# A change to a kernel

A Trainium2 kernel in raw Bass. Each change is traced through the code before it is run; then its result is given, and at the end why.

## The inputs

From the reference program:

~~~python
D_MODEL = 1024
BATCH = 1
SEQ = 256
DEPTH = 2
DEC_BATCH = 8
DEC_SEQ = 4
PAST_LEN = 256
PAGE_SIZE = 128
HEAD_DIM = 64
N_HEADS_A = 8
N_KV_A = 2
N_IDX_HEADS = 4
D_IDX = 64
IDX_TOPK_MAX = 256
N_HEADS_B = 8
N_KV_B = 2
MOBA_BLOCK = 256
MOBA_TOPK_MAX = 3
N_GROUPS = 4
EXPERTS_PER_GROUP = 8
N_EXPERTS = N_GROUPS * EXPERTS_PER_GROUP
D_EXPERT = 256
TOPK_IN_GROUP = 2
MOE_ROW_BLOCK = 128
ROPE_THETA = 10000.0
RMS_EPS = 1e-6
Q_BLOCK_DSA = 128
Q_BLOCK_MOBA = 32
WIDTH_A = N_HEADS_A * HEAD_DIM
KV_WIDTH_A = N_KV_A * HEAD_DIM
WIDTH_B = N_HEADS_B * HEAD_DIM
KV_WIDTH_B = N_KV_B * HEAD_DIM
IN_SPLITS = (WIDTH_A, KV_WIDTH_A, KV_WIDTH_A, N_IDX_HEADS * D_IDX, D_IDX, N_IDX_HEADS,
             WIDTH_B, KV_WIDTH_B, KV_WIDTH_B, D_MODEL, D_MODEL)
D_IN = sum(IN_SPLITS)
kernel_name = 'dsa_moba_hier_moe_decoder_step'
~~~

The reference program's inputs, by name, type and shape:

~~~text
x_prompt: float32 [1, 256, 1024]
x_sample: float32 [8, 4, 1024]
c_prompt: float32 [1, 1024]
c_sample: float32 [8, 1024]
cache_k_a: float32 [2, 20, 128, 2, 64]
cache_v_a: float32 [2, 20, 128, 2, 64]
cache_idx_k: float32 [2, 20, 128, 64]
cache_k_b: float32 [2, 20, 128, 2, 64]
cache_v_b: float32 [2, 20, 128, 2, 64]
page_table: int32 [8, 2]
w_ada: float32 [2, 1024, 6144]
b_ada: float32 [2, 6144]
g_mix: float32 [2, 1024]
w_in: float32 [2, 1024, 3908]
w_proj_a: float32 [2, 512, 1024]
w_proj_b: float32 [2, 512, 1024]
w_out: float32 [2, 1024, 1024]
g_ffn: float32 [2, 1024]
w_router_group: float32 [2, 1024, 4]
b_router_group: float32 [2, 4]
w_router_expert: float32 [2, 1024, 32]
b_router_expert: float32 [2, 32]
w_exp_gate: float32 [2, 32, 1024, 256]
w_exp_up: float32 [2, 32, 1024, 256]
w_exp_down: float32 [2, 32, 256, 1024]
g_final: float32 [1024]
~~~

## The kernel

This version passes the check below. Parts that the changes do not touch are left out, as marked.

~~~python
from contextlib import ExitStack
import concourse.bass as bass
import numpy as np
from concourse import mybir
F32 = mybir.dt.float32
I32 = mybir.dt.int32
ALU = mybir.AluOpType
ACT = mybir.ActivationFunctionType
AX = mybir.AxisListType.X
D = 1024
DEPTH = 2
NP, NB, TS = 256, 8, 4
NS = NB * TS
T = NP + NS
PAGE, PAGES, POOL = 128, 2, 20
PAST = PAGE * PAGES
HD = 64
NH, NKV, GQ = 8, 2, 4
NIDX = 4
N_EXP, D_EXP, N_GRP = 32, 256, 4
KEEP_P, KEEP_S = 64, 65
EPS = 1e-6
SCALE = HD ** -0.5
OFF = -1.0e30
KD = D // 128
NCOND = 1 + NB
NMOD = 6 * KD
SH1, SC1, GT1, SH2, SC2, GT2 = (i * KD for i in range(6))
PAIR = 2048
RING = 12
PAIRS = 144
ROUNDS = PAIRS // RING
P_MOD0 = 0
P_QI, P_KW, P_KAB, P_V, P_QA, P_QB, P_GATE = 8, 9, 10, 11, 12, 14, 16
P_MOD1, P_MOD2 = 24, 32
P_PROJ, P_OUT, P_EXP = 40, 44, 48
TB = T // 3
SLOTS = 2 * T
BLK = 32
MAXBLK = T // BLK
SLOTP = SLOTS + BLK
SB = [(i * 128, min(128, SLOTS - i * 128)) for i in range((SLOTS + 127) // 128)]
C_ID, C_ROT, C_ONE, C_LOW, C_SUM, C_ROW = (i * 128 for i in range(6))
C_HEAD = 896
C_COS = C_HEAD + 4
C_SIN = C_COS + T
C_CB0 = C_SIN + T
C_CB1 = C_CB0 + 128
C_SM = C_CB1 + 256
C_REV = C_SM + T
C_END = C_REV + T
S_WR = 0
S_GM = S_WR + KD * 36
S_GF = S_GM + KD
S_BA = S_GF + KD
S_BR = S_BA + NMOD
S_END = S_BR + 36
CHUNKS = ["qi0", "qi1", "ki", "ka", "kb"] + [f"qa{i}" for i in range(4)] + [f"qb{i}" for i in range(4)]
UNITS = [("b", 0, 0), ("b", 0, 1), ("b", 1, 0), ("b", 1, 1), ("b", 2, 0),
         ("a", 0, 0), ("a", 0, 1), ("a", 1, 0), ("a", 1, 1), ("a", 2, 0)]
def turned(u):
    return 1 if UNITS[u][1] == 0 else 2
BETWEEN = [[f"g{n}"] for n in range(16)] + [["mod1"], ["mt1"], ["mod2"], [], ["mt2"], []]
GATHERS = [(k, hf) for hf in range(2) for k in range(KD)]
TURNS = (0, 1, 2, 3, 4, 5)
ROWS_AT = 4
NEXT_AT = 10
NEXT_EARLY = 2
# ... lines 69 to 88 left out
    jobs += [f"h{n}" for n in TURNS] + ["rank"]
    for i, (k, hf) in enumerate(GATHERS):
        if i == ROWS_AT:
            jobs += ["rows"]
        if i == NEXT_AT and l + 1 < DEPTH:
            jobs += ["next_t"]
        jobs += [f"x{k}.{hf}"]
    jobs += [f"bc{i}" for i in range(4)]
    return jobs
PLAN = [(l, name) for l in range(DEPTH) for name in plan(l)]
NBANK = 4
def stream(l):
    dense = [(l, pair) for pair in range(P_QI, P_EXP)]
    if l == 0:
        dense = [(l, P_MOD0 + k) for k in range(KD)] + dense
    if l + 1 < DEPTH:
        dense += [(l + 1, P_MOD0 + k) for k in range(KD)]
    return dense + [(l, P_EXP + j) for j in range(3 * N_EXP) if j not in APART]
EXTRA = 7
ROUND = RING // 3
LATE = 1 + 5 * ROUND
APART = range(3 * LATE, 3 * LATE + EXTRA)
STREAM = [entry for l in range(DEPTH) for entry in stream(l)]
AT = {entry: i for i, entry in enumerate(STREAM)}
SOFT = [5 if u[1] == 2 else 7 for u in UNITS]
EXPS = [2 if u[1] == 2 else 4 for u in UNITS]
IX = 68
R_HOT, R_GAP, R_SEL0, R_SEL, R_WTS, ROUTE = 23, 24, 38, 45, 60, 64
def soft_end(u):
    return sum(SOFT[:u + 1])
class Banks:
    def __init__(self, full, drained, psum):
        self.full, self.drained, self.psum = full, drained, psum
        self.place = {job: (i % NBANK, i // NBANK) for i, job in enumerate(PLAN)}
    def ap(self, l, name):
        return self.psum[self.place[l, name][0]][:, :]
    def wait_free(self, eng, l, name):
        b, i = self.place[l, name]
        eng.wait_ge(self.drained[b], i + 1)
    def wait_full(self, eng, l, name):
        b, i = self.place[l, name]
        eng.wait_ge(self.full[b], i + 1)
    def wait_drained(self, eng, l, name):
        b, i = self.place[l, name]
        eng.wait_ge(self.drained[b], i + 2)
    def filled(self, ins, l, name):
        ins.then_inc(self.full[self.place[l, name][0]], 1)
    def done(self, ins, l, name):
        ins.then_inc(self.drained[self.place[l, name][0]], 1)
class Signal:
    def __init__(self, sem, per, ahead=0):
        self.sem, self.ahead, self.n, self.l = sem, ahead, 0, 0
        self.per = per if isinstance(per, tuple) else (per,) * DEPTH
    def begin(self, l):
        assert l == 0 or self.n == self.per[l - 1], (self.sem.name, self.n)
        self.l, self.n = l, 0
    def up(self, ins):
        self.n += 1
        assert self.n <= self.per[self.l], (self.sem.name, self.n)
        ins.then_inc(self.sem, 1)
    def wait(self, eng, l, n=None):
        n = self.per[l] if n is None else n
        eng.wait_ge(self.sem, sum(self.per[:l]) + n + self.ahead)
    def wait_so_far(self, eng, l):
        assert l == self.l
        self.wait(eng, l, self.n)
def begin(l, *signals):
    for signal in signals:
        signal.begin(l)
def bc(ap, shape):
    return ap.to_broadcast(shape)
def decoder_trunk(nc, wstream, small, consts, pages, page_table, x_in, c_in, gfin,
                  y_out, ka_out, kb_out, ki_out, vp_out, vs_out):
    with ExitStack() as ctx:
        def sb(name, shape, dt=F32):
            return ctx.enter_context(nc.sbuf_tensor(name, shape, dt))
        def sem(name):
            return ctx.enter_context(nc.semaphore(name))
        ring = sb("ring", [128, RING, PAIR])
        x = sb("x", [128, KD, T])
        h = sb("h", [128, KD, T])
        mod = sb("mod", [128, NMOD, NCOND])
        gsc = sb("gsc", [128, 2, KD, NCOND])
        sc = sb("sc", [128, KD, 32])
        sm = sb("sm", [128, DEPTH, S_END])
        cs = sb("cs", [128, C_END])
        gf = sb("gf", [128, KD])
        rms = sb("rms", [128, T])
        wi = sb("wi", [128, 3, 4])
        wrow = sb("wrow", [128, 8])
        qpad_i = sb("qpad_i", [128, NB, 32])
        qpad = sb("qpad", [128, NB, 32])
        stat = sb("stat", [128, 4, GQ])
        top = sb("top", [128, 8])
        table = sb("table", [1, 2, N_EXP + 1], I32)
        ptab = sb("ptab", [1, NB * PAGES], I32)
        dest = sb("dest", [128, 16, 3])
        cnt = sb("cnt", [128, 4, N_EXP])
        mraw = sb("mraw", [128, 512])
        yb = sb("yb", [128, 256])
        within_slots = sb("within_slots", [128, MAXBLK])
        fold = sb("fold", [128, 32])
        seqs = sb("seqs", [NCOND, NS])
        zero = sb("zero", [1, 16], mybir.dt.bfloat16)
        work = sb("work", [128, 21024])
        def carve(at, *shape):
            n = int(np.prod(shape))
            a = work[:, at:at + n]
            if len(shape) == 2:
                return a.rearrange("p (a b) -> p a b", b=shape[1])
            if len(shape) == 3:
                return a.rearrange("p (a b c) -> p a b c", b=shape[1], c=shape[2])
            return a
        ka, kb, ki = (carve(19392 + i * T, T) for i in range(3))
        v = carve(20256, 3, 256)
        q = {c: carve(i * T, T) for i, c in enumerate(["qi0", "qi1"] + CHUNKS[5:])}
        q.update(ki=ki[:, :], ka=ka[:, :], kb=kb[:, :])
        gate = carve(2880, 16, T)
        yT = carve(7488, 8, T)
        pg = carve(9792, NB, 3, PAST)
        scores = [carve(15936 + i * 1024, 1024) for i in range(2)]
        probsT = carve(17984, 2, 512)
        probsN = carve(19008, 256)
        bias_a = [carve(19264, 128), carve(0, 256), carve(256, T)]
        idx = [carve(7488, 128), carve(7616, 256), carve(7872, T)]
# ... lines 214 to 224 left out
        drow = carve(4864, 4, T)
        slot = carve(4864 + 4 * T, N_EXP * MAXBLK)
        shift_s = carve(8352, KD, NB)
        rt = [carve(4864 + i * 128, 128) for i in range(10)]
# ... lines 229 to 241 left out
        P = [ctx.enter_context(nc.psum_tensor(f"ps{i}", [128, 512], F32)) for i in range(8)]
        pgu, pgut, py, pzs = P[4:]
# ... lines 244 to 271 left out
        sq = Signal(sem("sq"), 2 * KD, KD)
        ss = Signal(sem("ss"), 2, 1)
        mean = Signal(sem("mean"), 2)
        root = Signal(sem("root"), 2)
        sq_added = Signal(sem("sq_added"), KD - 2)
        norm1 = Signal(sem("norm1"), (4 + KD // 2, 4 + KD))
        norm2 = Signal(sem("norm2"), 3)
        shift = Signal(sem("shift"), 2)
        shift_kept = Signal(sem("shift_kept"), 1)
# ... lines 281 to 283 left out
        rms_kept = Signal(sem("rms_kept"), 1)
        sample_norm = Signal(sem("sample_norm"), 3)
        counted = Signal(sem("counted"), 1)
        next_done = Signal(sem("next_done"), (1, 0))
        next_kept = Signal(sem("next_kept"), (1, 0))
        normed = Signal(sem("normed"), (KD // 2, KD))
        xgain = Signal(sem("xgain"), 2 * KD)
        cosed = Signal(sem("cosed"), len(CHUNKS), 1)
        roped = Signal(sem("roped"), len(CHUNKS), 1)
        turned_in = Signal(sem("turned_in"), len(CHUNKS))
        padded = Signal(sem("padded"), 12)
        ix = Signal(sem("ix"), IX)
        soft = Signal(sem("soft"), sum(SOFT))
        exps = Signal(sem("exps"), sum(EXPS))
# ... lines 298 to 300 left out
        rexp = Signal(sem("rexp"), 2)
        padded_x = Signal(sem("padded_x"), 1)
        xmoe = Signal(sem("xmoe"), 1)
        sqs = Signal(sem("sqs"), 1)
# ... lines 305 to 308 left out
        def within(at):
            return nc.s_assert_within(at, 0, SLOTS, skip_runtime_bounds_check_because="blocks start inside the expert's slots")
# ... lines 311 to 314 left out
        def hold(eng, count):
            eng.reg_alu(count, count, 0, ALU.max)
        def diag(t, rows0, rows, at=0, width=16):
            base = t[rows0:rows0 + rows, 0, at:at + 1]
            return bass.AP(base.tensor, base.offset, [list(base.ap[0]), [64, NB // 2], [48, 2], [1, width]])
        def unit_keys(u):
            return [128, 256, T][UNITS[u][1]]
        def by_seq(ap, n):
            return ap.rearrange("p k (b t) -> p k b t", t=TS)
        @block.sync
        def _(sp):
# ... lines 326 to 328 left out
            def load_pages(of, w0, n, s):
                for b in range(NB):
                    for p in range(PAGES):
                        page = sp.value_load(ptab[0:1, b * PAGES + p:b * PAGES + p + 1], min_val=0, max_val=POOL - 1)
                        src = pages[bass.ds(page + of * POOL, 1), :, w0 * 128:(w0 + n) * 128]
                        sp.dma_start(pg[:, b, 0:n, p * PAGE:(p + 1) * PAGE],
                                     src.rearrange("o p (n k) -> p (o n) k", n=n)).then_inc(s, 16)
            def load_extra(of, j):
                sp.dma_start(extra[j], wstream[of * PAIRS + P_EXP + APART[j]]).then_inc(extra_w[j], 16)
# ... lines 338 to 341 left out
            for i, (l, pair) in enumerate(STREAM):
# ... lines 343 to 362 left out
                sp.dma_start(ring[:, i % RING, :], wstream[l * PAIRS + pair]).then_inc(w_in[i % RING], 16)
        @block.gpsimd
        def _(g):
            nc.gpsimd.memset(qpad_i[:, :, :], 0.0).then_inc(zeroed, 1)
            nc.gpsimd.memset(qpad[:, :, :], 0.0).then_inc(zeroed, 1)
            nc.gpsimd.memset(yb[:, :], 0.0).then_inc(zeroed, 1)
            nc.gpsimd.memset(zero[:, :], 0.0).then_inc(zeroed, 1)
            nc.gpsimd.iota(within_slots[:, :], [[BLK, MAXBLK]], base=0, channel_multiplier=1,
                           allow_small_or_imprecise_dtypes=True).then_inc(slots_made, 1)
            g.wait_ge(slots_made, 1)
            for i in range(1, 4):
                part = within_slots[i * BLK:(i + 1) * BLK, :]
                nc.gpsimd.tensor_scalar(part, part, -1.0 * i * BLK, None, ALU.add).then_inc(slots_made, 1)
                g.wait_ge(slots_made, i + 1)
            g.sem_inc(cosed.sem, 1)
            g.wait_ge(zeroed, 4)
            def step(signal, ins):
                signal.up(ins)
                signal.wait_so_far(g, l)
            seen = g.alloc_register("pool_blocks")
            g.reg_mov(seen, 0)
            for l in range(DEPTH):
                g.dma_start(sm[:, l, :], small[l]).then_inc(small_in, 16)
            g.wait_ge(start_in, 16 * 2)
            g.wait_ge(extra_in, 16 * 2)
            for l in range(DEPTH):
                begin(l, sq_added, cosed, padded, padded_x, sample_norm)
                for i, c in enumerate(CHUNKS):
                    banks.wait_drained(g, l, f"p.{c}")
                    if i >= 2:
                        roped.wait(g, l, i - 1)
                    else:
                        roped.wait(g, l, 0)
                    step(cosed, nc.gpsimd.tensor_tensor(ropecos[i % 2], q[c], cos, ALU.mult))
                    if c == "kb":
                        for n in range(NIDX):
                            k, p0 = n // 2, (n % 2) * HD
                            roped.wait(g, l, 2)
                            step(padded, nc.gpsimd.tensor_copy(
                                diag(qpad_i, p0, HD, n * TS, TS),
                                q[f"qi{k}"][p0:p0 + HD, NP:T].rearrange("p (c b t) -> p c b t", b=2, t=TS)))
                for br in "ba":
                    roped.wait(g, l)
                    if br == "a":
                        banks.wait_full(g, l, "s4.1")
                    hold(g, seen)
                    for j in range(GQ):
                        step(padded, nc.gpsimd.tensor_copy(
                            diag(qpad, 0, 128, j * TS, TS),
                            q[f"q{br}{j}"][:, NP:T].rearrange("p (c b t) -> p c b t", b=2, t=TS)))
                for m in range(1, KD - 1):
                    sq.wait(g, l, m + 1)
                    step(sq_added, nc.gpsimd.tensor_tensor(sq_sum, sqt[0] if m == 1 else sq_sum, sqt[m % 2], ALU.add))
                xmix.wait(g, l)
                step(padded_x, nc.gpsimd.memset(xsort[:, :, SLOTS:SLOTP], 0.0))
                banks.wait_drained(g, l, "mt1")
                step(sample_norm, nc.gpsimd.tensor_tensor(shift_s, mod[:, SH2:SH2 + KD, 1:NCOND],
                                                          bc(mod[:, SH2:SH2 + KD, 0:1], [128, KD, NB]), ALU.subtract))
                logits.wait(g, l)
                rms_kept.wait(g, l)
                step(sample_norm, nc.gpsimd.tensor_tensor(h[:, :, NP:T], h[:, :, NP:T], bc(rms[:, NP:T].unsqueeze(1), [128, KD, NS]), ALU.mult))
                hs = by_seq(h[:, :, NP:T], KD)
                step(sample_norm, nc.gpsimd.tensor_tensor(hs, hs, bc(shift_s.unsqueeze(3), [128, KD, NB, TS]), ALU.add))
                route.wait(g, l)
                for k in range(KD):
                    for hf in range(2):
                        banks.wait_drained(g, l, f"x{k}.{hf}")
                hold(g, seen)
                with g.Fori(0, N_EXP) as e:
                    first = g.value_load(table[0:1, 0, bass.ds(e, 1)], min_val=0, max_val=SLOTS)
                    nblk = g.value_load(table[0:1, 1, bass.ds(e, 1)], min_val=1, max_val=MAXBLK)
                    with g.Fori(0, nblk) as b:
                        n = g.snap(seen, min_val=0, max_val=200)
                        at = within(first + b * BLK)
                        g.wait_ge(gu_done, n + 1)
                        nc.gpsimd.tensor_copy(xs[:, :, :], xsort[:, :, bass.ds(at, BLK)]).then_inc(x_staged, 1)
                        g.wait_ge(x_staged, n + 1)
                        g.reg_add(seen, seen, 1)
        @block.tensor
        def _(pe):
# ... lines 443 to 452 left out
            def add_square(k):
                return mm(pgu[:, 0:T], ones, h[:, k, :], start=(k == 0), stop=(k == KD - 1))
            for k in range(KD):
                pe.wait_ge(sq.sem, k + 1)
                last = add_square(k)
            last.then_inc(ss.sem, 1)
# ... lines 459 to 462 left out
            for l in range(DEPTH):
                begin(l, ss, shift, logits, spread_rms, counted, next_done)
                def weights(pair, of=l):
                    i = AT[of, pair]
                    pe.wait_ge(w_in[i % RING], 16 * (i // RING + 1))
                    return ring[:, i % RING, :]
                def job(name):
                    assert PLAN[len(issued)] == (l, name), (PLAN[len(issued)], name)
                    issued.append(name)
                    banks.wait_free(pe, l, name)
                    return banks.ap(l, name)
                def dense(out, w, rhs, stride=128, k0=0, n=KD):
                    for k in range(n):
                        last = mm(out, w[:, (k0 + k) * stride:(k0 + k) * stride + 128], rhs(k),
                                  start=(k == 0), stop=(k == n - 1))
                    return last
                used_up = []
                def free_after(name):
                    used_up.append(name)
                def free_used():
                    while used_up:
                        banks.wait_full(pe, l, used_up.pop(0))
                        pe.sem_inc(w_free, 1)
                def filled(ins, name):
                    banks.filled(ins, l, name)
                    free_used()
                def squares(m, n0):
                    if m:
                        sq.wait(pe, l, n0 + m)
                        last = add_square(m - 1)
                        if m == KD:
                            ss.up(last)
                def modulation(r, of, name):
                    ps = job(name)
                    for k in range(KD):
                        w = weights((P_MOD0, P_MOD1, P_MOD2)[r] + k, of)
                        for c in range(4):
                            last = mm(ps[32 * c:32 * c + 32, :], sc[:, k, :], w[:, c * 512:(c + 1) * 512],
                                      start=(k == 0), stop=(k == KD - 1), skip_group_check=True)
                        if k < KD - 1:
                            last.then_inc(w_free, 1)
                    filled(last, name)
                    free_after(name)
                def next_modulation(part):
                    for k in part:
                        w = weights(P_MOD0 + k, l + 1)
                        for c in range(4):
                            last = mm(pzs[32 * c:32 * c + 32, :], sc[:, k, :], w[:, c * 512:(c + 1) * 512],
                                      start=(k == 0), stop=(k == KD - 1), skip_group_check=True)
                        if k < KD - 1:
                            last.then_inc(w_free, 1)
                        else:
                            next_done.up(last)
                            next_done.wait(pe, l)
                            pe.sem_inc(w_free, 1)
                def turn_modulation(raw, name):
                    ps = job(name)
                    if raw == "next":
                        next_kept.wait(pe, l)
                    else:
                        banks.wait_drained(pe, l, raw)
                    for j in range(4):
                        last = nc.tensor.transpose(ps[:, j * 128:(j + 1) * 128], mraw[:, j * 128:(j + 1) * 128], ident)
                    filled(last, name)
# ... lines 527 to 529 left out
                def project(c, w, t):
                    ps = job(f"p.{c}")
                    for k in range(KD):
                        if c == "qi0" and l:
                            normed.wait(pe, l, k + 1)
                        elif c == "qi0" and k % 2:
                            norm1.wait(pe, l, 4 + (k + 1) // 2)
                        elif c == "qi0":
                            normed.wait(pe, l, k // 2 + 1)
                        last = mm(ps[:, 0:T], w[:, t * 1024 + k * 128:t * 1024 + (k + 1) * 128], h[:, k, :],
                                  start=(k == 0), stop=(k == KD - 1))
                    filled(last, f"p.{c}")
                def sample_scores(ps, qp, new_keys, part, p0, n):
                    hold(pe, seen)
                    for new in (True, False):
                        for odd in range(2):
                            for c in range(4):
                                b = 2 * c + odd
                                rhs = new_keys[p0:p0 + n, NP:T] if new else pg[p0:p0 + n, b, part, :]
                                last = mm(ps[32 * c:32 * c + 32, PAST:T] if new else ps[32 * c:32 * c + 32, 0:PAST],
                                          qp[p0:p0 + n, b, :], rhs, start=(odd == 0), stop=(odd == 1), skip_group_check=True)
                    return last
# ... lines 552 to 588 left out
                ps = job("Ls")
                padded.wait(pe, l, 4)
                pe.wait_ge(pages1_in, (l + 1) * (16 * NB * PAGES))
                last = sample_scores(ps, qpad_i, ki, 2, 0, 128)
# ... lines 593 to 620 left out
                def between(names):
                    for name in names:
                        if name[0] == "g":
                            n = int(name[1:])
                            w = weights(P_GATE + n // 2)
                            ps = job(name)
                            filled(dense(ps[:, 0:T], w[:, (n % 2) * 1024:(n % 2) * 1024 + 1024], lambda k: h[:, k, :]), name)
                            if n % 2:
                                free_after(name)
                        else:
                            r = int(name[-1])
                            if name[:-1] == "mod":
                                modulation(r, l, name)
                            else:
                                turn_modulation(f"mod{r}", name)
                def score_jobs(u):
# ... lines 637 to 649 left out
                    else:
                        padded.wait(pe, l, 8 if br == "b" else 12)
                        if br == "a":
                            pe.wait_ge(pages2_in, (l + 1) * (16 * NB * PAGES))
# ... lines 654 to 722 left out
                for m in range(KD):
                    if m == 1:
                        shift_kept.wait(pe, l)
                        mm(py[0:TB, 160:196], bc(ident[0:NCOND, 0:1], [NCOND, TB]), shw, start=True, stop=True)
                        mm(py[0:TB - NS, 196:232], bc(ident[0:NCOND, 0:1], [NCOND, TB - NS]), shw, start=True, stop=True)
# ... lines 728 to 738 left out
                def route_logits(k):
                    xgain.wait(pe, l, 2 * (k + 1))
                    for tb in range(3):
                        last = mm(py[0:TB, tb * 36:(tb + 1) * 36], h[:, k, tb * TB:(tb + 1) * TB],
                                  sm[:, l, S_WR + k * 36:S_WR + (k + 1) * 36], start=(k == 0 and tb == 0), stop=(k == KD - 1),
                                  skip_group_check=True)
                    if k == KD - 1:
                        logits.up(last)
                for m in range(KD):
# ... lines 748 to 754 left out
                    if m:
                        route_logits(m - 1)
                sq_added.wait(pe, l)
                for tb in range(3):
                    mm(pgut[0:TB, tb:tb + 1], sq_sum[:, tb * TB:(tb + 1) * TB], ones[:, 0:1], start=(tb == 0), stop=False,
                       skip_group_check=True)
                sq.wait(pe, l, KD)
                for tb in range(3):
                    last = mm(pgut[0:TB, tb:tb + 1], sqt[1][:, tb * TB:(tb + 1) * TB], ones[:, 0:1], start=False, stop=True,
# ... lines 764 to 768 left out
                def turn_h(n):
                    ps = job(f"h{n}")
                    tb, k0 = n // 2, 4 * (n % 2)
                    for i in range(4):
                        last = nc.tensor.transpose(ps[0:TB, i * 128:(i + 1) * 128], h[:, k0 + i, tb * TB:(tb + 1) * TB], ident)
                    filled(last, f"h{n}")
# ... lines 775 to 780 left out
                spread_rms.up(last)
                sample_norm.wait(pe, l)
                for n in TURNS[4:]:
                    turn_h(n)
# ... lines 785 to 828 left out
                def clear():
                    for i in range(4):
                        banks.wait_drained(pe, l, f"bc{i}")
                    for z in zbanks:
                        last = mm(z[:, :], bc(zero[:, 0:1], [1, 128]), bc(zero[:, 0:1], [1, 512]), start=True, stop=False, skip_group_check=True)
                    last.then_inc(cleared, 1)
                    pe.wait_ge(cleared, l + 1)
                def expert_weight(e, i, rounds=0):
                    j = 3 * e + i
                    if j in APART:
                        pe.wait_ge(extra_w[APART.index(j)], 16 * (l + 1))
                        return extra[APART.index(j)]
                    at = AT[l, P_EXP + j]
                    pe.wait_ge(w_in[at % RING], rounds * 16 + 16 * (at // RING + 1))
                    return ring[:, at % RING, :]
                def combine(n, last_one=False):
                    pe.wait_ge(y_kept, n + 1)
                    pe.wait_ge(comb_ready, n + 1)
                    for i in range(2):
                        for c in range(4):
                            mm(zbanks[c][:, i * NP:(i + 1) * NP], yb[32 * c:32 * c + 32, i * 128:(i + 1) * 128],
                               comb[32 * c:32 * c + 32, 0:NP], start=False, stop=last_one, skip_group_check=True)
                    for c in range(4):
                        last = mm(pzs[32 * c:32 * c + 32, 0:256], comb[32 * c:32 * c + 32, NP:T], yb[32 * c:32 * c + 32, :],
                                  start=False, stop=last_one, skip_group_check=True)
                    last.then_inc(combined, 1)
                def down(n, e, rounds=0):
                    w = expert_weight(e, 2, rounds)
                    pe.wait_ge(hdn_ready, n + 1)
                    for f in range(2):
                        for c in range(4):
                            last = mm(py[32 * c:32 * c + 32, 0:256], hdn[:, f, :], w[:, f * D + c * 256:f * D + (c + 1) * 256],
                                      start=(f == 0), stop=(f == 1), skip_group_check=True)
                    last.then_inc(y_done, 1)
                def up(ws):
                    n = pe.snap(seen, min_val=0, max_val=200)
                    pe.wait_ge(x_staged, n + 1)
                    for k in range(KD):
                        c = k % 4
                        last = mm(pgu[32 * c:32 * c + 32, :], xs[:, k, :], ws[k // 4][:, c * 512:(c + 1) * 512],
                                  start=(k < 4), stop=(k >= 4), skip_group_check=True)
                    last.then_inc(gu_done, 1)
                    return n
                def turn(n):
                    pe.wait_ge(gu_kept, n + 1)
                    for i in range(4):
                        last = mm(pgut[:, i * BLK:(i + 1) * BLK], gu[:, i * 128:(i + 1) * 128], fold[:, :], start=True, stop=True)
                    last.then_inc(gut_done, 1)
                def turn_and_combine(n):
                    turn(n)
                    combine(n)
                    pe.reg_add(seen, seen, 1)
                def look_ahead(next_blocks):
                    pe.reg_mov(blocks, blocks_ahead)
                    pe.reg_mov(blocks_ahead, pe.value_load(next_blocks, min_val=1, max_val=MAXBLK))
                    return pe.snap(blocks, min_val=1, max_val=MAXBLK)
                def first_expert(next_blocks):
# ... lines 886 to 891 left out
                    pe.reg_add(seen, seen, 1)
                    with pe.If(more > 1):
                        with pe.Fori(1, more) as b:
                            n = up(ws)
                            down(n, 0)
                            turn_and_combine(n)
                    pe.wait_ge(gu_done, pe.snap(seen, min_val=0, max_val=200) + 1)
                    pe.sem_inc(w_free, 2)
                def expert(e, next_blocks, rounds=0):
                    ws = [expert_weight(e, i, rounds) for i in range(2)]
                    hold(pe, seen)
                    n = up(ws)
                    more = look_ahead(next_blocks)
                    down(n, e - 1, rounds)
                    with pe.If(more > 1):
                        with pe.Fori(1, more) as b:
                            turn_and_combine(pe.snap(seen, min_val=0, max_val=200))
                            down(up(ws), e, rounds)
                    held = [j for j in range(3 * e - 1, 3 * e + 2) if j not in APART]
                    if held:
                        pe.wait_ge(y_done, pe.snap(seen, min_val=1, max_val=200))
                        pe.sem_inc(w_free, len(held))
                    turn_and_combine(pe.snap(seen, min_val=0, max_val=200))
                ahead = pe.value_load(table[0:1, 1, 0:1], min_val=1, max_val=MAXBLK)
                pe.reg_mov(blocks_ahead, ahead)
                first_expert(table[0:1, 1, 1:2])
                with pe.Fori(0, (LATE - 1) // ROUND) as er:
                    for j in range(ROUND):
                        expert(1 + j, table[0:1, 1, bass.ds(er * ROUND + j + 2, 1)], er)
                for e in range(LATE, N_EXP):
                    expert(e, table[0:1, 1, e + 1:e + 2])
                total = pe.snap(seen, min_val=1, max_val=200)
                down(total, N_EXP - 1)
                pe.wait_ge(y_done, total)
                pe.sem_inc(w_free, 1)
                combine(total, True)
                pe.wait_ge(zs_kept, l + 1)
                for i in range(2):
                    last = nc.tensor.transpose(pgut[:, i * 128:(i + 1) * 128], gu[:, i * 128:(i + 1) * 128], ident)
                last.then_inc(zs_turned, 1)
                for m in range(KD):
                    sq.wait(pe, l, KD + m + 1)
                    mm(pgu[:, 0:NP], ones, squared[:, m, 0:NP], start=(m == 0), stop=(m == KD - 1))
                sqs.wait(pe, l)
                for m in range(KD):
                    last = mm(pgu[:, NP:T], ones, squared[:, m, NP:T], start=(m == 0), stop=(m == KD - 1))
                ss.up(last)
            assert len(issued) == len(PLAN)
        @block.scalar
        def _(a):
            act = nc.scalar.activation
            a.dma_start(gf[:, :], gfin).then_inc(extra_in, 16)
            a.dma_start(ptab[:, :], page_table).then_inc(extra_in, 16)
            a.wait_ge(zeroed, 4)
            a.wait_ge(cond_in, 16)
            act(sc[:, :, :], sc[:, :, :], ACT.Silu).then_inc(silu_c, 1)
            a.wait_ge(start_in, 16 * 2)
            for k in range(KD):
                act(h[:, k, :], x[:, k, :], ACT.Square).then_inc(sq.sem, 1)
            seen = a.alloc_register("act_blocks")
            a.reg_mov(seen, 0)
            for l in range(DEPTH):
                def copy_out(name, out, src):
                    banks.wait_full(a, l, name)
                    banks.done(act(out, src, ACT.Copy), l, name)
                def square_root(which, ap):
                    mean.wait(a, l, which + 1)
                    root.up(act(ap, ap, ACT.Sqrt))
                def between(names):
                    for name in names:
                        if name[0] == "g":
                            banks.wait_full(a, l, name)
                            banks.done(act(gate[:, int(name[1:]), :], banks.ap(l, name)[:, 0:T], ACT.Sigmoid), l, name)
                        elif name[:3] == "mod":
                            copy_out(name, mraw[:, :], banks.ap(l, name))
                begin(l, root, exps, rexp, sq, normed, sqs, shift_kept, rms_kept, next_kept)
                square_root(0, rms[:, :])
                if l == 0:
                    between(["mod0"])
                    norm1.wait(a, l, 4)
                    for k in range(0, KD, 2):
                        normed.up(act(h[:, k, 0:NP], h[:, k, 0:NP], ACT.Identity, scale=gsc[:, 0, k, 0:1], bias=mod[:, SH1 + k, 0:1]))
                else:
                    for k in range(KD):
                        norm1.wait(a, l, 4 + k + 1)
                        normed.up(act(h[:, k, 0:NP], h[:, k, 0:NP], ACT.Identity, bias=mod[:, SH1 + k, 0:1]))
                def raw(c):
                    i = CHUNKS.index(c)
                    ps = banks.ap(l, f"p.{c}")
                    banks.wait_full(a, l, f"p.{c}")
                    act(q[c], ps[:, 0:T], ACT.Copy)
                    if i >= 3:
                        roped.wait(a, l, i - 2)
                    for p0 in range(0, 128, HD):
                        act(swapped[i % 3][p0:p0 + 32, :], ps[p0 + 32:p0 + 64, 0:T], ACT.Copy, scale=-1.0)
                        ins = act(swapped[i % 3][p0 + 32:p0 + 64, :], ps[p0:p0 + 32, 0:T], ACT.Copy)
                    banks.done(ins, l, f"p.{c}")
                raw("qi0")
# ... lines 990 to 1013 left out
                for i in range(len(UNITS) + 1):
# ... lines 1015 to 1024 left out
                    if i < len(UNITS):
# ... lines 1026 to 1029 left out
                        for j in range(n):
                            exps.up(act(s[:, j, :], s[:, j, :], ACT.Exp, bias=stat[:, 1, j:j + 1], accum_out=stat[:, 2, j:j + 1]))
                    between(BETWEEN[2 * i + 1])
                    if i:
# ... lines 1034 to 1052 left out
                for k in range(KD):
                    xmix.wait(a, l, k + 1)
                    if k > 1:
                        sq_added.wait(a, l, max(1, k - 2))
                    sq.up(act(sqt[k % 2], x[:, k, :], ACT.Square))
                square_root(1, dest[0:TB, 15, :])
# ... lines 1059 to 1067 left out
                ex = rt[2][0:TB, 0:12]
                rexp.up(act(ex, rt[1][0:TB, 0:12], ACT.Exp))
                route.wait(a, l, R_GAP)
                rexp.up(act(dest[0:TB, 6, :], dest[0:TB, 5, :], ACT.Exp))
                if l + 1 < DEPTH:
                    next_done.wait(a, l)
                    next_kept.up(act(mraw[:, :], pzs[:, :], ACT.Copy))
                for k, hf in GATHERS:
                    banks.wait_full(a, l, f"x{k}.{hf}")
# ... lines 1077 to 1082 left out
                hold(a, seen)
                with a.Fori(0, N_EXP) as e:
                    nblk = a.value_load(table[0:1, 1, bass.ds(e, 1)], min_val=1, max_val=MAXBLK)
                    with a.Fori(0, nblk) as b:
                        n = a.snap(seen, min_val=0, max_val=200)
                        a.wait_ge(gu_done, n + 2)
# ... lines 1089 to 1095 left out
                for k in range(KD):
                    zp.wait(a, l, k + 1)
                    sq.up(act(squared[:, k, 0:NP], x[:, k, 0:NP], ACT.Square))
                xmoe.wait(a, l)
                sqs.up(act(squared[:, :, NP:T], x[:, :, NP:T], ACT.Square))
                a.wait_ge(rows_out, (l + 1) * (16 * 5))
            a.wait_ge(final, 1)
            act(rms[:, :], rms[:, :], ACT.Sqrt).then_inc(final_rt, 1)
            for k in range(0, KD, 4):
                a.wait_ge(final, 2 + k + 4)
# ... lines 1106 to 1108 left out
        @block.vector
        def _(d):
            V = nc.vector
            d.sem_inc(roped.sem, 1)
            d.sem_inc(y_kept, 1)
            d.sem_inc(comb_ready, 1)
            d.wait_ge(start_in, 16 * 2)
            d.wait_ge(extra_in, 16 * 2)
            V.tensor_reduce(fold[:, :], ident.rearrange("p (c s) -> p s c", c=4), AX, ALU.add).then_inc(fold_made, 1)
            V.tensor_copy(seqs[:, :].rearrange("p (b t) -> p b t", t=TS),
                          bc(ident[0:NCOND, 1:NCOND].unsqueeze(2), [NCOND, NB, TS])).then_inc(seqs_made, 1)
            seen = d.alloc_register("dve_blocks")
            d.reg_mov(seen, 0)
            for l in range(DEPTH):
                begin(l, mods, mean, norm2, roped, turned_in, ix, soft, merged, xgain, xmix, route, xmoe, xtmp, xtmp4, zp, shifted)
                if l == 0:
                    begin(l, norm1)
                def scales():
                    ss.wait(d, l, 0)
                    mean.up(V.tensor_scalar(rms[:, :], pgu[:, 0:T], 1.0 / D, EPS, ALU.mult, ALU.add))
                    root.wait(d, l, 1)
                    norm1.up(V.reciprocal(rms[:, :], rms[:, :]))
                    norm1.wait_so_far(d, l)
                hs = by_seq(h[:, :, NP:T], KD)
                hs_shape = [128, KD, NB, TS]
                def add_bias(r, of, name):
                    shape = [128, 4, 4, NCOND]
                    banks.wait_full(d, l, name)
                    banks.done(V.tensor_tensor(
                        mod[:, r * 16:(r + 1) * 16, :].rearrange("p (c j) n -> p c j n", c=4),
                        banks.ap(l, name).rearrange("p (j c n) -> p c j n", j=4, c=4)[:, :, :, 0:NCOND],
                        bc(sm[:, of, S_BA + r * 16:S_BA + (r + 1) * 16].rearrange("p (c j) -> p c j", c=4).unsqueeze(3), shape),
                        ALU.add), l, name)
                    banks.wait_drained(d, l, name)
                def gain(which, of, g0, s0):
                    mods.up(V.scalar_tensor_tensor(gsc[:, which, :, :], mod[:, s0:s0 + KD, :], 1.0,
                                                   bc(sm[:, of, g0:g0 + KD].unsqueeze(2), [128, KD, NCOND]), ALU.add, ALU.mult))
                    mods.wait_so_far(d, l)
                scales()
                if l == 0:
                    norm1.up(V.tensor_tensor(h[:, :, :], x[:, :, :], bc(rms[:, :].unsqueeze(1), [128, KD, T]), ALU.mult))
                    d.wait_ge(small_in, DEPTH * 16)
                    add_bias(0, 0, "mt0")
                    gain(0, 0, S_GM, SC1)
                    norm1.wait_so_far(d, l)
                    norm1.up(V.tensor_tensor(hs, hs, bc(gsc[:, 0, :, 1:NCOND].unsqueeze(3), hs_shape), ALU.mult))
                else:
                    norm1.up(V.tensor_tensor(h[:, :, NP:T], h[:, :, NP:T], bc(rms[:, NP:T].unsqueeze(1), [128, KD, NS]), ALU.mult))
                norm1.wait_so_far(d, l)
                norm1.up(V.tensor_tensor(hs, hs, bc(mod[:, SH1:SH1 + KD, 1:NCOND].unsqueeze(3), hs_shape), ALU.add))
                if l == 0:
                    for k in range(1, KD, 2):
                        norm1.up(V.tensor_scalar(h[:, k, 0:NP], h[:, k, 0:NP], gsc[:, 0, k, 0:1], mod[:, SH1 + k, 0:1], ALU.mult, ALU.add))
                else:
                    for k in range(KD):
                        norm1.up(V.scalar_tensor_tensor(h[:, k, 0:NP], x[:, k, 0:NP], gsc[:, 0, k, 0:1], rms[:, 0:NP], ALU.mult, ALU.mult))
                def rope(c):
                    i = roped.n
                    banks.wait_drained(d, l, f"p.{c}")
                    rot = swapped[i % 3]
                    turned_in.up(V.tensor_tensor(rot, rot, sin, ALU.mult))
                    turned_in.wait_so_far(d, l)
                    cosed.wait(d, l, i + 1)
                    roped.up(V.tensor_tensor(q[c], ropecos[i % 2], rot, ALU.add))
                def step(ins):
                    ix.up(ins)
                    ix.wait_so_far(d, l)
                def select():
                    for tb in range(3):
# ... lines 1178 to 1185 left out
                        if tb == 2:
                            step(V.max(top[:, :], seen_keys))
                            step(V.scalar_tensor_tensor(b, seen_keys, top[:, 0:1], cs[:, C_REV:C_REV + T], ALU.is_ge, ALU.mult))
                            step(V.tensor_reduce(top[:, 0:1], b, AX, ALU.max))
                            step(V.tensor_scalar(b, b, top[:, 0:1], None, ALU.is_equal))
                            step(V.tensor_tensor(seen_keys, seen_keys, idx[tb], ALU.is_equal))
                            step(V.tensor_tensor(b, seen_keys, b, ALU.subtract))
# ... lines 1193 to 1222 left out
                for u, (br, tb, pair) in enumerate(UNITS):
# ... lines 1224 to 1242 left out
                    if br == "b":
                        for _ in range(3):
                            next(selection, None)
                    exps.wait(d, l, sum(EXPS[:u + 1]))
                    soft.up(V.reciprocal(stat[:, 3, 0:n], stat[:, 2, 0:n]))
                    soft.wait_so_far(d, l)
# ... lines 1249 to 1268 left out
                def add_gated(name, m, gt, signal):
                    ps = banks.ap(l, name)
                    banks.wait_full(d, l, name)
                    if m:
                        signal.wait_so_far(d, l)
                    xtmp.up(V.tensor_tensor(tmp4, ps[:, NP:T].rearrange("p (b t) -> p b t", t=TS),
                                            bc(mod[:, gt + m, 1:NCOND].unsqueeze(2), [128, NB, TS]), ALU.mult))
                    banks.done(V.scalar_tensor_tensor(x[:, m, 0:NP], ps[:, 0:NP], mod[:, gt + m, 0:1], x[:, m, 0:NP],
                                                      ALU.mult, ALU.add), l, name)
                    xtmp.wait_so_far(d, l)
                    signal.up(V.tensor_tensor(x[:, m, NP:T], x[:, m, NP:T], rms[:, 0:NS], ALU.add))
# ... lines 1280 to 1287 left out
                def r(ins):
                    route.up(ins)
                    route.wait_so_far(d, l)
                def trio(i):
                    return dest[0:TB, i, :]
                def spread(ap, n):
                    return bc(ap.unsqueeze(2), [TB, 3, n])
                def first_best(vals, best, out, n, tmp):
                    r(V.tensor_reduce(best, vals, AX, ALU.max))
                    r(V.tensor_tensor(tmp, vals, spread(best, n), ALU.subtract))
                    r(V.scalar_tensor_tensor(out, tmp, 0.0, bc(cs[0:TB, C_REV:C_REV + n].unsqueeze(1), [TB, 3, n]),
                                             ALU.is_ge, ALU.mult))
                    r(V.tensor_reduce(trio(4), out, AX, ALU.max))
                    r(V.tensor_tensor(out, out, spread(trio(4), n), ALU.is_equal))
# ... lines 1302 to 1305 left out
                mean.up(V.tensor_scalar(trio(15), pgut[0:TB, 0:3], 1.0 / D, EPS, ALU.mult, ALU.add))
                root.wait(d, l, 2)
                norm2.up(V.reciprocal(trio(15), trio(15)))
                norm2.wait_so_far(d, l)
# ... lines 1310 to 1361 left out
                r(V.tensor_copy(table[:, 1, N_EXP:N_EXP + 1], cs[0:1, C_ONE:C_ONE + 1]))
                rexp.wait(d, l, 1)
                r(V.tensor_reduce(trio(3), e4, AX, ALU.add))
                rexp.wait(d, l)
                r(V.scalar_tensor_tensor(trio(3), trio(6), 1.0, trio(3), ALU.add, ALU.mult))
                r(V.reciprocal(trio(7), trio(3)))
# ... lines 1368 to 1427 left out
            ss.wait(d, DEPTH, 0)
            V.tensor_scalar(rms[:, :], pgu[:, 0:T], 1.0 / D, EPS, ALU.mult, ALU.add).then_inc(final, 1)
            d.wait_ge(final_rt, 1)
            V.reciprocal(rms[:, :], rms[:, :]).then_inc(final, 1)
            d.wait_ge(final, 2)
            for k in range(KD):
                V.scalar_tensor_tensor(h[:, k, :], x[:, k, :], gf[:, k:k + 1], rms[:, :], ALU.mult, ALU.mult).then_inc(final, 1)
def constants():
    c = np.zeros((128, C_END), np.float32)
# ... lines 1437 to 1450 left out
    pos = np.concatenate([np.arange(NP), PAST + np.tile(np.arange(TS), NB)]).astype(np.float32)
# ... lines 1452 to 1463 left out
def kernel(x_prompt, x_sample, c_prompt, c_sample, cache_k_a, cache_v_a, cache_idx_k, cache_k_b, cache_v_b,
# ... lines 1465 to 1468 left out
    def arr(a):
        return np.asarray(a)
    def cols(w):
        return w.reshape(-1, 128, w.shape[-1]).transpose(1, 0, 2)
# ... lines 1473 to 1478 left out
    QA, KA, VA, QI, KI, WI, QB, KB, VB, GA, GB = (slice(at[i], at[i + 1]) for i in range(11))
    heads = [np.concatenate([np.arange(64 * j, 64 * j + 64), np.arange(64 * (j + 4), 64 * (j + 4) + 64)]) for j in range(4)]
    def put(l, pair, t, w):
        w = cols(w)
        ws[l, pair, :, t * 1024:t * 1024 + w.shape[1] * w.shape[2]] = w.reshape(128, -1)
    for l in range(DEPTH):
        for r, pair in enumerate((P_MOD0, P_MOD1, P_MOD2)):
# ... lines 1486 to 1519 left out
    def keys_across(a):
        return arr(a).reshape(DEPTH * POOL, PAGE, -1).transpose(0, 2, 1)
# ... lines 1522 to 1531 left out
    i = {n: nc.dram_tensor(n, a.shape, mybir.dt.from_np(a.dtype), kind="ExternalInput").ap() for n, a in ins.items()}
    o = {n: nc.dram_tensor("out_" + n, s, F32, kind="ExternalOutput").ap() for n, s in outs.items()}
# ... lines 1534 to 1538 left out
    def rows(a):
        return a.transpose(0, 2, 1)
    def prompt(a):
        return np.ascontiguousarray(a[:, :NP]).reshape(DEPTH, 1, NP, -1)
    def sample(a):
        return np.ascontiguousarray(a[:, NP:]).reshape(DEPTH, NB, TS, -1)
    vv = np.concatenate([g["vp"].reshape(DEPTH, NP, 256), g["vs"]], axis=1)
    parts = [rows(g["ka"]), vv[..., :128], rows(g["kb"]), vv[..., 128:], rows(g["ki"])]
    def by_head(a, i):
        return a.reshape(a.shape[:3] + (NKV, HD)) if i < 4 else a
# ... lines 1549 to 1551 left out
~~~

## The check

Each version is built for the chip and then run in the instruction-level simulator with its race detector on. The run must end, and the outputs must be finite and agree with the reference within bounds. A version can fail by a data race, a semaphore race, a deadlock, NaN or inf, wrong values, a read of memory that it has not written, or a refusal by the build. The simulator fills memory that was never written with NaN and refuses most reads of bytes that still belong to an earlier tile. The race detector takes semaphore waits and drains, with what follows from them, as order. Queue order serves between TensorE's matmuls and transposes, except in the row-tile case below; on another engine it does not order a compute instruction's write after an earlier compute instruction's read, whatever the distance. It also counts as data races, when nothing orders them, two engines on one PSUM bank and 32-partition quadrant, reads included; two matmuls from different row tiles of one tiling mode into one bank and quadrant; and two Pool instructions in which different Q7 cores both read or both write the same 16 partitions, the cores being counted from each operand's start partition. A wait on an engine's compute instruction covers its earlier compute instructions. Most reads of SBUF or PSUM bytes last written under another tensor's name are refused, padding included.

## Change 1, to the kernel above

~~~diff
--- before.py
+++ after.py
@@ -189,6 +189,7 @@
         within_slots = sb("within_slots", [128, MAXBLK])
         fold = sb("fold", [128, 32])
         seqs = sb("seqs", [NCOND, NS])
+        zz=sb("zz",[128,1])
         zero = sb("zero", [1, 16], mybir.dt.bfloat16)
         work = sb("work", [128, 21024])
         def carve(at, *shape):
@@ -386,7 +387,9 @@
             g.wait_ge(start_in, 16 * 2)
             g.wait_ge(extra_in, 16 * 2)
             for l in range(DEPTH):
-                begin(l, sq_added, cosed, padded, padded_x, sample_norm)
+                begin(l, root, sq_added, cosed, padded, padded_x, sample_norm)
+                mean.wait(g, l, 1)
+                root.up(nc.gpsimd.tensor_scalar(rms[:, :], rms[:, :], -0.5, None, ALU.pow))
                 for i, c in enumerate(CHUNKS):
                     banks.wait_drained(g, l, f"p.{c}")
                     if i >= 2:
@@ -964,8 +967,7 @@
                             banks.done(act(gate[:, int(name[1:]), :], banks.ap(l, name)[:, 0:T], ACT.Sigmoid), l, name)
                         elif name[:3] == "mod":
                             copy_out(name, mraw[:, :], banks.ap(l, name))
-                begin(l, root, exps, rexp, sq, normed, sqs, shift_kept, rms_kept, next_kept)
-                square_root(0, rms[:, :])
+                begin(l, exps, rexp, sq, normed, sqs, shift_kept, rms_kept, next_kept)
                 if l == 0:
                     between(["mod0"])
                     norm1.wait(a, l, 4)
@@ -1127,7 +1129,7 @@
                     ss.wait(d, l, 0)
                     mean.up(V.tensor_scalar(rms[:, :], pgu[:, 0:T], 1.0 / D, EPS, ALU.mult, ALU.add))
                     root.wait(d, l, 1)
-                    norm1.up(V.reciprocal(rms[:, :], rms[:, :]))
+                    norm1.up(V.tensor_copy(zz[:,0:1], rms[:, 0:1]))
                     norm1.wait_so_far(d, l)
                 hs = by_seq(h[:, :, NP:T], KD)
                 hs_shape = [128, KD, NB, TS]
~~~

### Trace

1. The hunks, in order.
 - Allocation: adds SBUF `zz`, [128,1] F32, 4 bytes per partition.
 - Pool: adds `root` to `begin`, a wait on `mean`, and an in-place `pow` of -0.5 on `rms` that raises `root`.
 - Scalar: drops `root` from `begin` and drops `square_root(0, rms[:, :])`, which carried `mean.wait(a, l, 1)` and one `root.up`.
 - Vector: `V.reciprocal(rms, rms)` becomes `V.tensor_copy(zz[:,0:1], rms[:, 0:1])`, which still raises `norm1`.

2. Space for `zz`. The printed `sb` tensors include ring 98304, work 84096, x and h 18432, cs 9744 and sm 3104. With mod 1728, gsc 576, sc 1024, rms 1152, the two qpads 2048, mraw 2048, yb 1024 and the small ones 1564, the total is 224844 bytes. The Trainium skill's SBUF page gives 224 KiB active, 229376 bytes. It also names a 16 KiB descriptor scratch, but the passing kernel already exceeds 212992, so that reserve cannot be what bounds this build. The 4 new bytes leave 4528 below the active size. Allocations in omitted lines cannot be added up, and growth is one word.

3. Operands of the new Pool instruction. `rms` is SBUF F32 on input and output, same partitions, so the GpSimd ban on PSUM is not touched. The Trainium skill does not say how `pow` behaves on Pool. Arithmetically, (mean + EPS)^-0.5 equals the former square root then reciprocal.

4. Is `rms` ordered between engines? Vector writes it with `mean.up(V.tensor_scalar(rms[:, :], pgu[:, 0:T], ...))`. Pool executes `mean.wait(g, l, 1)`: value 1 in layer 0, and 2 + 1 = 3 in layer 1. Vector then has `root.wait(d, l, 1)`: 1 in layer 0, 3 in layer 1, followed by the copy and the multiplies. Write, rewrite and read are chained. `zz` is written by this copy and read nowhere. Its second write in layer 1 follows `norm1.wait_so_far` of layer 0 on the same engine.

5. Could the hardware waits form a cycle? In layer 0, Pool reaches the new wait after `start_in` and `extra_in`. Vector reaches `mean.up` after `ss`, which the tensor engine raises from Scalar's initial squares. None of these needs Pool's pow. In layer 1, Pool comes from its expert loop, and Vector's `mean.up` needs the layer's closing `ss.up`. Pool's own work for that is finished when its loop ends. No cycle appears.

6. The host-side counters of `Signal` need the same care, since `root` is now raised from two block functions. `root = Signal(sem("root"), 2)` gives `per = (2, 2)`. The contract is `assert l == 0 or self.n == self.per[l - 1], (self.sem.name, self.n)` in `begin`, after which `self.l, self.n = l, 0`.

7. Run the Pool function by hand. It is printed without an omission from its first `memset` to its last `reg_add`.
 - l = 0: `begin(0, root, ...)` takes the `l == 0` branch and sets `root.n = 0`. The new `root.up(...)` makes `root.n = 1`, and `1 <= 2` holds.
 - The rest of layer 0 raises `cosed`, `padded`, `sq_added`, `padded_x` and `sample_norm`, never `root`. The other `root.up` is inside `square_root` in the Scalar function: `square_root(1, dest[0:TB, 15, :])`.
 - l = 1: `begin(1, root, ...)` evaluates `self.n == self.per[0]`, that is 1 == 2, which is false.

8. Could Scalar's raise arrive between the two trips? Pool's program and Scalar's are each one Python function with its own `for l in range(DEPTH)`. The Pool loop goes from trip 0 to trip 1 without returning, so Scalar's function cannot supply the second count in between. If Scalar's function ran first, its counts would be wiped by Pool's `begin(0, root)`, which zeroes `n`. Either order reaches trip 1 with `n = 1`. The assertion fires with ("root", 1).

9. Check that the passing code met the same assertion. There Scalar began `root`, called `square_root(0, ...)` and `square_root(1, ...)` in one trip, and arrived at l = 1 with n = 2. For the other names in Pool's `begin`, `cosed` is raised 13 times against `len(CHUNKS)` = 13, `padded` 4 + 4 + 4 = 12, `sq_added` 6 = KD - 2, `padded_x` 1 and `sample_norm` 3. Only `root` disagrees.

10. Remaining place: Scalar no longer waits on `mean` at layer start. In layer 0 its readers of `h` wait on `norm1` 4, in layer 1 on `norm1` 5 and up, both after Vector's `root.wait`. That stays ordered.

11. Weighing. The data flow through `rms` is ordered and the formula is equivalent. The split of `root` between two engine functions breaks the per-layer count, though. The assertion in `Signal.begin` should stop construction in Pool's second layer, before any simulation, on every schedule. Forecast: the build refuses the kernel.

Verdict before the run: the build refuses it (chance of passing: 3 in 100).

### Result

The version was refused by the build.

~~~text
AssertionError: tensor_scalar on nc.gpsimd: op0=pow and op1=bypass must each be one of bypass, add, subtract, mult, max, min, is_equal, is_gt, is_ge, is_le, is_lt, the Pool engine's TENSOR_SCALAR op set (neuron-cc: NCC_IXCG966 "Instruction engine check failed (Pool)"; a bit-vector op pair is a Vector-engine-only form there, NCC_IBIR766). not_equal and the bit-vector ops run on nc.vector.tensor_scalar; divide, pow, mod and abs_max on neither engine's tensor_scalar
  line 1536, in kernel: decoder_trunk(nc, i["wstream"], i["small"], i["consts"], i["pages"], i["page_table"], i["x_in"], i["c_in"], i["gfin"],
  line 365, in decoder_trunk: @block.gpsimd
  line 392, in _: root.up(nc.gpsimd.tensor_scalar(rms[:, :], rms[:, :], -0.5, None, ALU.pow))
~~~

## Trying a fix

The message refuses line 392: `nc.gpsimd.tensor_scalar(rms[:, :], rms[:, :], -0.5, None, ALU.pow)` has op0=pow, outside Pool's set, and pow is on neither engine's `tensor_scalar`, so moving it to Vector cannot help. The added pow line set it off. Behind it waits the count of steps 7 and 8: `root` begun in Pool has n = 1 against per 2 at l = 1. A repair must supply mean^-0.5 from permitted operations and give each `Signal` one raising function. Since m^-0.5 = exp(-0.5 ln m), Scalar can take `Ln`, Pool multiply by -0.5, Scalar take `Exp` and raise `root`. This keeps the power, Pool's share and Vector's copy in place of the reciprocal, which restoring `square_root(0, rms[:, :])` alone would not. No other pow is printed.

~~~diff
--- before.py
+++ after.py
@@ -275,4 +275,6 @@
         mean = Signal(sem("mean"), 2)
         root = Signal(sem("root"), 2)
+        rms_log = Signal(sem("rms_log"), 1)
+        rms_half = Signal(sem("rms_half"), 1)
         sq_added = Signal(sem("sq_added"), KD - 2)
         norm1 = Signal(sem("norm1"), (4 + KD // 2, 4 + KD))
@@ -388,7 +390,7 @@
             g.wait_ge(extra_in, 16 * 2)
             for l in range(DEPTH):
-                begin(l, root, sq_added, cosed, padded, padded_x, sample_norm)
-                mean.wait(g, l, 1)
-                root.up(nc.gpsimd.tensor_scalar(rms[:, :], rms[:, :], -0.5, None, ALU.pow))
+                begin(l, rms_half, sq_added, cosed, padded, padded_x, sample_norm)
+                rms_log.wait(g, l)
+                rms_half.up(nc.gpsimd.tensor_scalar(rms[:, :], rms[:, :], -0.5, None, ALU.mult))
                 for i, c in enumerate(CHUNKS):
                     banks.wait_drained(g, l, f"p.{c}")
@@ -968,5 +970,9 @@
                         elif name[:3] == "mod":
                             copy_out(name, mraw[:, :], banks.ap(l, name))
-                begin(l, exps, rexp, sq, normed, sqs, shift_kept, rms_kept, next_kept)
+                begin(l, root, rms_log, exps, rexp, sq, normed, sqs, shift_kept, rms_kept, next_kept)
+                mean.wait(a, l, 1)
+                rms_log.up(act(rms[:, :], rms[:, :], ACT.Ln))
+                rms_half.wait(a, l)
+                root.up(act(rms[:, :], rms[:, :], ACT.Exp))
                 if l == 0:
                     between(["mod0"])
~~~

Pool now uses `mult`, which its set allows. Scalar again raises `root` twice per layer, while `rms_log` and `rms_half` rise once each, so every `begin` assertion holds. The in-place writes of `rms` are chained: `mean`, `rms_log`, `rms_half`, `root`. No wait cycle appears, because Pool reaches its new wait from input loads or its finished expert loop. Risks are two more semaphores, support for `Ln`, and rounding that could tip a near tie in routing or key selection. Chance of passing: 80 in 100.

The patched version passed the check.

The run confirms that the patched version builds and passes the simulator's check; it was not run on a chip. The patch cures the fault: the power is computed with permitted operations, and `root` is raised by Scalar alone. It gives up the single-instruction power and Scalar's release from the start of each layer, and adds two semaphores. The count fault of `root` was mended in the same patch, so no run shows it alone.

## Why change 1 failed

The deciding rule is the op set that the build's message prints for Pool's `tensor_scalar`: op0 and op1 must each belong to it, and op0 does not. The call is refused while the kernel is being built, so no semaphore value or memory order takes part.

Python evaluates the argument of `root.up(...)` before entering `up`. The refusal therefore comes on the first trip, l = 0, just after `begin(l, root, ...)` and `mean.wait(g, l, 1)`, and the second trip's `begin` is never reached.

Before the change these lines had no such op. Scalar's `square_root(0, rms[:, :])` took `ACT.Sqrt` and Vector took `V.reciprocal`, neither of them a `tensor_scalar`.

The rule for the fault behind it is the assertion in `Signal.begin`: at l = 1 a signal must have been raised its full count for layer 0 since the last `begin`. No run has shown that assertion firing.

On a chip. The build refuses this version, so no program exists and nothing reaches a chip.

The trace in hindsight. Wrong cause: the trace forecast a refusal from the count of `root`, but the build refused pow. Step 8's "The assertion fires with ("root", 1)" is false: the message is the `tensor_scalar` assertion, raised on the first trip. Step 11's "should stop construction in Pool's second layer" is false likewise: it stopped in layer 0.

Step 3 met the deciding line and left open "how `pow` behaves on Pool"; the result settles that doubt. The counting in steps 6, 7 and 9 holds (1 against 2), so it is a real fault, latent and not run. The patched version lacks it: Scalar begins `root` and raises it twice per layer, and Pool raises `rms_half` instead. Step 2's 224844 bytes recount correctly.

To carry over. When a change moves arithmetic to another engine or brings in a new ALU op, check that the op is in that engine's set for that instruction before following counters of later trips. An open legality question on the first new instruction, where the check is made at the call as here, is met before any assertion in the second layer.
